# A change to a kernel

A Trainium2 kernel in Tile. Each change is traced through the code before it is run; then its result is given, and at the end why.

## The inputs

From the reference program:

~~~python
D_MODEL = 2048
BATCH = 1
SEQ = 256
DEPTH = 1
DEC_BATCH = 8
DEC_SEQ = 4
PAST_LEN = 2048
PAGE_SIZE = 128
D_CONV = D_MODEL // 2
CONV_A_WIDTH = 3
N_HEADS = 8
HEAD_DIM = 128
D_GDN = N_HEADS * HEAD_DIM
GDN_CONV_WIDTH = 4
CHUNK = 64
D_FF = 4 * D_MODEL
ALPHA = (2 * DEPTH) ** 0.25
BETA_INIT = (8 * DEPTH) ** -0.25
LN_EPS = 1e-5
NORM_EPS = 1e-6
SPLITS = (D_CONV, D_CONV, D_CONV, D_GDN, D_GDN, D_GDN, D_GDN, N_HEADS, N_HEADS, D_MODEL, D_MODEL)
D_PROJ = sum(SPLITS)
kernel_name = 'hybrid_shortconv_gdn_deepnorm_step'
_drawn_inputs = setup_inputs
def setup_inputs(seed: int = 0) -> dict:
    key = jax.random.key(seed)
    ks = jax.random.split(key, 24)
    f32 = jnp.float32
    nrm = lambda k, shape, s: jax.random.normal(k, shape, f32) * s
    col_scale = jnp.concatenate([
        jnp.ones((2 * D_CONV,), f32), jnp.full((D_CONV,), BETA_INIT, f32),
        jnp.ones((2 * D_GDN,), f32), jnp.full((D_GDN,), BETA_INIT, f32),
        jnp.ones((D_GDN + 2 * N_HEADS + 2 * D_MODEL,), f32)])
    dt = jnp.exp(jax.random.uniform(ks[5], (DEPTH, N_HEADS), f32, np.log(1e-3), np.log(1e-1)))
    return {
        'x_prompt': nrm(ks[0], (BATCH, SEQ, D_MODEL), 1.0),
        'x_sample': nrm(ks[1], (DEC_BATCH, DEC_SEQ, D_MODEL), 1.0),
        'state_conv_a': nrm(ks[2], (DEPTH, DEC_BATCH, CONV_A_WIDTH - 1, D_CONV), 1.0),
        'state_gdn_conv': nrm(ks[3], (DEPTH, DEC_BATCH, GDN_CONV_WIDTH - 1, 3 * D_GDN), 1.0),
        'state_gdn': nrm(ks[4], (DEPTH, DEC_BATCH, N_HEADS, HEAD_DIM, HEAD_DIM), 0.1),
        'w_in': nrm(ks[6], (DEPTH, D_MODEL, D_PROJ), D_MODEL ** -0.5) * col_scale,
        'conv_a_w': nrm(ks[7], (DEPTH, CONV_A_WIDTH, D_CONV), CONV_A_WIDTH ** -0.5),
        'gdn_conv_w': nrm(ks[8], (DEPTH, GDN_CONV_WIDTH, 3 * D_GDN), GDN_CONV_WIDTH ** -0.5),
        'a_log': jnp.log(jax.random.uniform(ks[9], (DEPTH, N_HEADS), f32, 1.0, 16.0)),
        'dt_bias': dt + jnp.log(-jnp.expm1(-dt)),
        'gdn_norm_w': 1.0 + nrm(ks[10], (DEPTH, HEAD_DIM), 0.02),
        'w_a_out': nrm(ks[11], (DEPTH, D_CONV, D_MODEL), BETA_INIT * D_CONV ** -0.5),
        'w_b_out': nrm(ks[12], (DEPTH, D_GDN, D_MODEL), BETA_INIT * D_GDN ** -0.5),
        'w_o': nrm(ks[13], (DEPTH, D_MODEL, D_MODEL), BETA_INIT * D_MODEL ** -0.5),
        'ln1_g': 1.0 + nrm(ks[14], (DEPTH, D_MODEL), 0.02),
        'ln1_b': nrm(ks[15], (DEPTH, D_MODEL), 0.02),
        'w_up': nrm(ks[16], (DEPTH, D_MODEL, D_FF), BETA_INIT * D_MODEL ** -0.5),
        'w_down': nrm(ks[17], (DEPTH, D_FF, D_MODEL), BETA_INIT * D_FF ** -0.5),
        'ln2_g': 1.0 + nrm(ks[18], (DEPTH, D_MODEL), 0.02),
        'ln2_b': nrm(ks[19], (DEPTH, D_MODEL), 0.02),
    }
def setup_inputs(seed=0):
    import zlib
    import numpy as np
    out = dict(_drawn_inputs(seed))
    spreads = {}
    factors = {'gdn_norm_w': 32.5, 'ln1_g': 7.372, 'ln1_b': 7.294, 'ln2_g': 8.091, 'ln2_b': 8.28}
    for name, (base, spread) in spreads.items():
        noise = np.random.default_rng([zlib.crc32(name.encode()), seed]).standard_normal(out[name].shape)
        drawn = base * np.exp(spread * noise) if base else spread * noise
        out[name] = __import__('jax').numpy.asarray(drawn.astype(out[name].dtype))
    for name, factor in factors.items():
        out[name] = (out[name] * factor).astype(out[name].dtype)
    return out
~~~

## The kernel

This version passes the check below. Parts that the changes do not touch are left out, as marked.

~~~python
from contextlib import ExitStack
import numpy as np
import concourse.bass as bass
import concourse.tile as tile
from concourse import mybir
from concourse._compat import with_exitstack
F32 = mybir.dt.float32
F32R = mybir.dt.float32r
I32 = mybir.dt.int32
AF = mybir.ActivationFunctionType
ALU = mybir.AluOpType
PSUM = bass.MemoryType.PSUM
P = 128
D = 2048
NP_ = 256
NS = 32
NT = NP_ + NS
NX = NT + 2
KT = D // P
H = 8
DFF = 8192
ALPHA = 2.0 ** 0.25
# ... lines 23 to 27 left out
GW = 256
KB = 4
AHEAD = 3
def _constants():
    k = np.arange(P)[:, None]
    m = np.arange(P)[None, :]
# ... lines 34 to 41 stand in the diff
    i = np.arange(64)[None, :]
    f["lc"] = (k % 64) <= i
    f["mbias"] = np.where((k % 64) <= i, 0.0, -1e30)
# ... lines 45 to 52 left out
    same = k // 4 == m // 4
# ... lines 54 to 81 left out
def hybrid_kernel(ctx: ExitStack, tc: tile.TileContext, A):
    nc = tc.nc
    ctx.enter_context(tc.manual_schedule())
    def pool(name, bufs=1, **kw):
        return ctx.enter_context(tc.tile_pool(name=name, bufs=bufs, **kw))
    cp = pool("cp")
    wp = pool("wp", 4)
# ... lines 89 to 93 left out
    def nm(s):
        counter[0] += 1
        return f"{s}{counter[0]}"
    def gtile():
        n = nm("g")
        return gp.tile([P, 512], F32, tag="g", name=n)
    def bc(ap, n):
        sh = list(ap.shape)
        return ap.unsqueeze(len(sh)).to_broadcast(sh + [n])
    def bmid(ap, n):
        sh = list(ap.shape)
        return ap.unsqueeze(1).to_broadcast([sh[0], n] + sh[1:])
    act, dve, pe, gps, sp = nc.scalar, nc.vector, nc.tensor, nc.gpsimd, nc.sync
    def tt(out, a, b, op):
        dve.tensor_tensor(out=out, in0=a, in1=b, op=op)
    def stt(out, a, s, b, o0, o1):
        dve.scalar_tensor_tensor(out=out, in0=a, scalar=s, in1=b, op0=o0, op1=o1)
    MUL, ADD, SUB, MIN, MAX = ALU.mult, ALU.add, ALU.subtract, ALU.min, ALU.max
    w_in = A["w_in"][0]
    blocks = []
    def add_group(W, col0, row0, nk, acts, evac, width=NT):
        gi = dict(W=W, col0=col0, acts=acts, evac=evac, width=width)
        for j in range(nk // KB):
# ... lines 117 to 122 stand in the diff
        if i >= len(blocks):
            return
        gi, r0, k0, _, _ = blocks[i]
        t = wp.tile([P, KB, GW], F32, tag="raw", name=nm("raw"))
# ... lines 127 to 141 stand in the diff
            gi["ps"] = acp.tile([P, 2, 512], F32, tag="acc", name=nm("acc"))
        ps = gi["ps"]
        h, l = his.pop(i), los.pop(i)
        ah, al = gi["acts"]()
        n = gi["width"]
        for k in range(KB):
            for t in range(2):
                o = ps[:, t, 0:n]
                wh = h[:, k, t * P:(t + 1) * P]
                wl = l[:, k, t * P:(t + 1) * P]
                xh_, xl_ = ah[:, k0 + k, 0:n], al[:, k0 + k, 0:n]
                st = first and k == 0
                en = last and k == KB - 1
# ... lines 155 to 160 stand in the diff
    cf = cp.tile([P, CF.shape[1]], F32, name="cf")
    ci = cp.tile([P, CI.shape[1]], I32, name="ci")
    def cst(n):
        a, b = CF_AT[n]
        return cf[:, a:b]
    def msk(n):
        a, b = CI_AT[n]
        return ci[:, a:b]
    ident = cst("ident")
    ones = cst("ones")
    xh = xp.tile([P, KT, NT], F32R, tag="XH", name="xh")
    xl = xp.tile([P, KT, NT], F32R, tag="XL", name="xl")
    ao = ap_.tile([P, 2, H, NT], F32, tag="ao", name="ao")
    a_f, o_f = ao[:, 0], ao[:, 1]
    hw = cp.tile([P, 24, 28], F32, name="hw")
    hwa = cp.tile([P, 8, 19], F32, name="hwa")
    lnp = cp.tile([P, 33], F32, name="lnp")
    wbar = cp.tile([P, KT, 16], F32, name="wbar")
    wba = cp.tile([P, KT, 32], F32R, name="wba")
    arow = cp.tile([P, 2, 8], F32, name="arow")
    epsc = cp.tile([P, 3], F32, name="epsc")
    stB = cp.tile([P, 24, 27], F32, name="stB")
    stA = cp.tile([P, 8, 18], F32, name="stA")
    gd = {}
    acts_x = lambda: (xh, xl)
# ... lines 186 to 197 stand in the diff
                act.copy(pad[:, 3:259], ps[:, t, 0:NP_])
                act.copy(sm[:, :, 3:7], ps[:, t, NP_:NT].rearrange("p (b s) -> p b s", s=4))
                c = cv[:, 0:312]
# ... lines 201 to 224 stand in the diff
        for sec, c0 in ((1, C_K), (0, C_Q), (2, C_V)):
            for p in range(2):
                add_group(w_in, c0 + 512 * G + GW * p, 0, KT, acts_x, conv_evac(sec, G, p))
        mark["kqv_end", G] = len(blocks)
    def h_evac(p):
        def f(ps):
            hs = gd["pool"].tile([P, 2, NT], F32, tag="hs", name=nm("hs"))
            act.copy(hs, ps[:, :, 0:NT])
            gd["hs"] = hs
        return [f]
# ... lines 235 to 242 stand in the diff
            tt(pc[:, :, 2:258], ps[:, :, 0:NP_], hs[:, :, 0:NP_], MUL)
            for t in range(2):
                sm = pc[:, t, 258:306].rearrange("p (b s) -> p b s", s=6)
# ... lines 246 to 248 left out
        def f2(ps):
            pc, cc = gd["pc"], gd["cc"]
            for t in range(2):
                ti = 2 * p + t
                c = cc[:, t, 0:304]
                dve.tensor_scalar(out=c, in0=pc[:, t, 0:304], scalar1=hwa[:, ti, 16:17], scalar2=None, op0=MUL)
                for j in range(1, 3):
                    stt(c, pc[:, t, j:j + 304], hwa[:, ti, 16 + j:17 + j], c, MUL, ADD)
                gps.tensor_copy(stA[:, ti, :].rearrange("p (g j) -> p g j", j=2),
                                pc[:, t, 256:310].rearrange("p (g s) -> p g s", s=6)[:, :, 0:2])
# ... lines 259 to 284 left out
    ph = {}
# ... lines 286 to 311 left out
    def wo_evac(p):
# ... lines 313 to 346 left out
        def sums(ps):
# ... lines 348 to 351 left out
            else:
                s2 = ph["pool"].tile([P, 2, NT], F32, tag="sg", name=nm("sq"), bufs=2)
# ... lines 354 to 356 left out
        def both(*fs):
            def f(ps):
                for g in fs:
                    g(ps)
            return f
        if p == 0:
# ... lines 363 to 369 stand in the diff
        for t, u in ((s1, da), (s2, qa)):
            pe.matmul(t[:, 0:NT], ones, u[:, 0, :], start=True, stop=False)
            pe.matmul(t[:, 0:NT], ones, u[:, 1, :], start=False, stop=True)
# ... lines 373 to 376 left out
        act.activation(va, va, AF.Sqrt, bias=epsc[:, 0:1])
        dve.reciprocal(out=av, in_=va)
        stt(nb, dm, -1.0, av, MUL, MUL)
# ... lines 380 to 385 stand in the diff
            t = ph["pool"].tile([P, 2, NT], F32, tag="yt", name=nm("x1"), bufs=2)
            tt(t, ph["dh"][:, q, 0:NT], ph["dl"][:, q, 0:NT], ADD)
            tt(t, t, bmid(av, 2), MUL)
# ... lines 389 to 399 stand in the diff
            if p == 0:
                ph["hh"] = xp.tile([P, KT, NT], F32R, tag="XH", name=nm("hh"))
                ph["hl"] = xp.tile([P, KT, NT], F32R, tag="XL", name=nm("hl"))
# ... lines 403 to 406 left out
            act.copy(w, ps[:, :, NT:NX])
            tt(q, ps[:, :, 0:NT], bmid(av, 2), MUL)
            for u in range(2):
# ... lines 410 to 418 stand in the diff
            tt(a, a, ps[:, :, 0:NT], ADD)
        if c == 3:
            return [f, lambda ps: out_tiles(p)]
        return [f]
    def out_tiles(p):
# ... lines 424 to 430 left out
        g1, g2 = gtile(), gtile()
# ... lines 432 to 464 left out
    for c in range(4):
        for p in range(8):
            add_group(A["w_up"][0], 2048 * c + GW * p, 0, KT, lambda: (ph["dh"], ph["dl"]), up_evac(c, p), NX)
        if c == 3:
            mark["down3"] = len(blocks)
        for p in range(8):
# ... lines 471 to 476 stand in the diff
    sp.dma_start(cf[:, 0:128], A["cf"][:, 0:128])
    for i in range(4):
        c = slice(512 * i, 512 * i + 512)
# ... lines 480 to 495 left out
    sp.dma_start(arow[:, 0, :], A["a_log"].to_broadcast([P, 8]))
    sp.dma_start(arow[:, 1, :], A["dt_bias"].to_broadcast([P, 8]))
# ... lines 498 to 512 stand in the diff
            for u in range(12):
                t = 12 * q + u
                pe.transpose(g[:, u * 28:u * 28 + 28], hwr[:, t * P:(t + 1) * P], ident[0:28, 0:28])
# ... lines 516 to 521 left out
        act.copy(lnp, g[:, 160:193])
        act.copy(wba[:, :, 0:16], wbar)
        tt(wba[:, :, 16:32], wbar, wba[:, :, 0:16], SUB)
# ... lines 525 to 540 stand in the diff
        u = cp.tile([P, 3, 8], F32, name="gu")
        e = cp.tile([P, 3, 8], F32, name="ge")
        w = cp.tile([P, 3, 8], F32, name="gw")
# ... lines 544 to 554 left out
        g2 = cp.tile([P, 2, 8, 2], F32, name="g2")
        tt(g2, bc(g[:, 0:2, :], 2), cst("hmask").unsqueeze(1).unsqueeze(1).to_broadcast([P, 2, 8, 2]), MUL)
        gm = cp.tile([P, 8, 8], F32, name="gm")
        tt(gm, bmid(g[:, 2, :], 8), bc(cst("bm3"), 8), MUL)
        yield
# ... lines 560 to 763 stand in the diff
        vns = T([P, P], "vns")
        act.mul(vns, pv_[:, 0:P], sc[:, 1:2])
        tt(vm, bmid(vns, 8), bc(cst("bmask"), P), MUL)
        yield
        po = gtile()
# ... lines 769 to 838 stand in the diff
        yield
        for hh in range(4):
# ... lines 841 to 850 left out
    def states():
        for q in range(6):
            pt = gtile()
# ... lines 854 to 861 left out
        for q in range(2):
            pt = gtile()
# ... lines 864 to 866 left out
            act.copy(st[0:18, 0:512], pt[0:18, :])
            c = slice(512 * q, 512 * q + 512)
            gps.dma_start(A["new_conv_a_prompt"][0, 0, :, c], st[0:2, 0:512])
# ... lines 870 to 907 stand in the diff
                for _ in sgen:
                    pass
# ... lines 910 to 915 stand in the diff
            gcm.__exit__(None, None, None)
            p3 = pool("p3")
            ph["pool"] = p3
# ... lines 919 to 928 left out
        if i == mark["down3"]:
            ph["gb"] = ph["pool"].tile([P, 2, D], F32, tag="R3", name="gb2")
# ... lines 931 to 938 stand in the diff
    final()
_INS = ['x_prompt', 'x_sample', 'state_conv_a', 'state_gdn_conv', 'state_gdn', 'w_in', 'conv_a_w', 'gdn_conv_w',
# ... lines 941 to 962 left out
~~~

## The check

Each version is built for the chip and then run in the instruction-level simulator with its race detector on. The run must end, and the outputs must be finite and agree with the reference within bounds. A version can fail by a data race, a semaphore race, a deadlock, NaN or inf, wrong values, a read of memory that it has not written, or a refusal by the build. The simulator fills memory that was never written with NaN and refuses most reads of bytes that still belong to an earlier tile. Tile gives a tile its slot at its first write; tiles of one tag take their slots in the order in which the code first writes them, while other ready work may be reordered; a deadlock over slots is found when the kernel is built.

## Change 1, to the kernel above

~~~diff
--- before.py
+++ after.py
@@ -34,8 +34,6 @@
     f = {}
     f["ident"] = k == m
     f["lcum"] = (k <= m) & (k // 64 == m // 64)
-    ms = m ^ 64
-    f["lswap"] = (k <= ms) & (k // 64 == ms // 64)
     f["lrem"] = (k > m) & (k // 64 == m // 64)
     f["ones"] = np.ones((P, P))
     f["hm"] = k // 64 == m // 64
@@ -117,6 +115,7 @@
             blocks.append((gi, row0 + j * KB * P, j * KB, j == 0, j == nk // KB - 1))
     raw, his, los = {}, {}, {}
     due = {}
+    fill = []
     def at(i, f):
         due.setdefault(i, []).append(f)
     def load(i):
@@ -127,15 +126,14 @@
         sp.dma_start(t, gi["W"][r0:r0 + KB * P, gi["col0"]:gi["col0"] + GW]
                      .rearrange("(k p) c -> p k c", p=P))
         raw[i] = t
-    def split(i):
-        if i >= len(blocks):
-            return
-        t = raw.pop(i)
-        h = wp.tile([P, KB, GW], F32R, tag="hi", name=nm("hi"))
-        l = wp.tile([P, KB, GW], F32R, tag="lo", name=nm("lo"))
-        act.copy(h, t)
-        tt(l, t, h, SUB)
-        his[i], los[i] = h, l
+    def split_hi(i):
+        if i < len(blocks):
+            his[i] = wp.tile([P, KB, GW], F32R, tag="hi", name=nm("hi"))
+            act.copy(his[i], raw[i])
+    def split_lo(i):
+        if i < len(blocks):
+            los[i] = wp.tile([P, KB, GW], F32R, tag="lo", name=nm("lo"))
+            tt(los[i], raw.pop(i), his[i], SUB)
     def matmuls(i):
         gi, r0, k0, first, last = blocks[i]
         if first:
@@ -155,6 +153,8 @@
                 pe.matmul(o, wh, xh_, start=st, stop=False)
                 pe.matmul(o, wh, xl_, start=False, stop=False)
                 pe.matmul(o, wl, xh_, start=False, stop=en)
+                if fill:
+                    fill.pop(0)()
         if last:
             for n, f in enumerate(gi["evac"]):
                 at(i + 1 + n, lambda f=f: f(ps))
@@ -186,12 +186,14 @@
     hooks = {}
     def conv_evac(sec, G, p):
         def piece(t):
+            hh = 2 * p + t
+            ti = sec * 8 + 4 * G + hh
+            tl = {}
             def f(ps):
                 gpool = gd["pool"]
-                hh = 2 * p + t
-                ti = sec * 8 + 4 * G + hh
-                pad = gpool.tile([P, 320], F32, tag="pad", name=nm("pad"), bufs=2)
-                cv = gpool.tile([P, 320], F32, tag="cv", name=nm("cv"), bufs=2)
+                w1 = gpool.tile([P, 640], F32, tag="w1", name=nm("w1"), bufs=2)
+                pad, cv = w1[:, 0:320], w1[:, 320:640]
+                tl["cv"] = cv
                 sm = pad[:, 259:315].rearrange("p (b s) -> p b s", s=7)
                 gps.memset(pad[:, 0:3], 0.0)
                 gps.tensor_copy(sm[:, :, 0:3], hw[:, ti, 0:24].rearrange("p (b j) -> p b j", j=3))
@@ -201,24 +203,26 @@
                 dve.tensor_scalar(out=c, in0=pad[:, 0:312], scalar1=hw[:, ti, 24:25], scalar2=None, op0=MUL)
                 for j in range(1, 4):
                     stt(c, pad[:, j:j + 312], hw[:, ti, 24 + j:25 + j], c, MUL, ADD)
+                gps.tensor_copy(stB[:, ti, :].rearrange("p (g j) -> p g j", j=3),
+                                pad[:, 256:319].rearrange("p (g s) -> p g s", s=7)[:, :, 0:3])
+            def f2(ps):
+                cv = tl["cv"]
                 cs = cv[:, 259:315].rearrange("p (b s) -> p b s", s=7)[:, :, 0:4]
                 if sec == 2:
-                    v = gd["v", G]
-                    act.activation(v[:, hh, :], cv[:, 0:NP_], AF.Silu)
+                    act.activation(gd["v", G][:, hh // 2, :, hh % 2, :],
+                                   cv[:, 0:NP_].rearrange("p (c x) -> p c x", c=4), AF.Silu)
                     act.activation(gd["vs", G][:, hh], cs, AF.Silu)
                 else:
-                    dst = gd["kq", G][:, hh].rearrange("p (b s) c -> p b s c", b=2)
-                    src = cv[:, 0:NP_].rearrange("p (b s c) -> p b s c", b=2, s=2)
-                    if sec == 1:
-                        dst = dst[:, :, 0:4:3, :]
-                    else:
-                        dst = dst[:, :, 1:3, :]
-                    act.activation(dst, src, AF.Silu)
+                    side_ = hh % 2 if sec == 1 else 1 - hh % 2
+                    act.activation(gd["kq", G][:, hh, :, side_, :],
+                                   cv[:, 0:NP_].rearrange("p (c x) -> p c x", c=4), AF.Silu)
                     act.activation(gd["kqs", G][:, 1 - sec, hh], cs, AF.Silu)
-                gps.tensor_copy(stB[:, ti, :].rearrange("p (g j) -> p g j", j=3),
-                                pad[:, 256:319].rearrange("p (g s) -> p g s", s=7)[:, :, 0:3])
-            return f
-        return [piece(0), piece(1)]
+            return f, f2
+        (a0, a1), (b0, b1) = piece(0), piece(1)
+        def last(ps):
+            a1(ps)
+            b1(ps)
+        return [a0, b0, last]
     mark = {}
     for G in range(2):
         mark["kqv", G] = len(blocks)
@@ -235,8 +239,8 @@
     def gc_evac(p):
         def f(ps):
             pool_ = gd["pool"]
-            pc = pool_.tile([P, 2, 312], F32, tag="pc", name=nm("pc"), bufs=1)
-            cc = pool_.tile([P, 2, 312], F32, tag="cc", name=nm("cc"), bufs=1)
+            pc, cc = (pool_.tile([P, 640], F32, tag="w1", name=nm("w1"), bufs=2).rearrange("p (t c) -> p t c", t=2)
+                      for _ in range(2))
             gd["pc"], gd["cc"] = pc, cc
             hs = gd["hs"]
             gps.memset(pc[:, :, 0:2], 0.0)
@@ -363,7 +367,7 @@
             return [resid, shift, both(scaled, sums)]
         if p < 7:
             return [resid, both(scaled, sums)]
-        return [both(resid, scaled, sums), norms]
+        return [both(resid, scaled, sums), lambda ps: None, norms]
     def norms(ps):
         qa, da = ph["qa"], ph["da"]
         s1, s2 = gtile(), gtile()
@@ -380,6 +384,7 @@
         act.mul(lnp[:, 16:32], lnp[:, 16:32], ALPHA)
         ph["acc"] = ph["pool"].tile([P, KT, NT], F32, tag="R1", name="acc")
     def residual1(p):
+        tl = {}
         def f():
             _, _, av, nb = ph["ln"]
             q = slice(2 * p, 2 * p + 2)
@@ -389,11 +394,17 @@
             for u in range(2):
                 k = 2 * p + u
                 stt(t[:, u, :], nb, lnp[:, k:k + 1], t[:, u, :], MUL, ADD)
-                act.activation(ph["acc"][:, k, :], t[:, u, :], AF.Identity, bias=lnp[:, 16 + k:17 + k], scale=ALPHA)
-        return f
+            tl["t"] = t
+        def f2():
+            for u in range(2):
+                k = 2 * p + u
+                act.activation(ph["acc"][:, k, :], tl["t"][:, u, :], AF.Identity, bias=lnp[:, 16 + k:17 + k],
+                               scale=ALPHA)
+        return f, f2
     for p in range(8):
         add_group(A["w_o"][0], GW * p, 0, KT, lambda: (ph["mh"], ph["ml"]), wo_evac(p))
     def up_evac(c, p):
+        tl = {}
         def f(ps):
             pl = ph["pool"]
             _, _, av, nb = ph["ln"]
@@ -410,9 +421,12 @@
                 stt(q[:, u, :], nb, w[:, u, 0:1], q[:, u, :], MUL, ADD)
                 act.activation(r[:, u, :], q[:, u, :], AF.Relu, bias=w[:, u, 1:2])
             tt(q, r, r, MUL)
-            act.copy(ph["hh"][:, s, :], q)
-            tt(ph["hl"][:, s, :], q, ph["hh"][:, s, :], SUB)
-        return [f]
+            tl["q"] = q
+        def f2(ps):
+            s = slice(2 * p, 2 * p + 2)
+            act.copy(ph["hh"][:, s, :], tl["q"])
+            tt(ph["hl"][:, s, :], tl["q"], ph["hh"][:, s, :], SUB)
+        return [f, f2]
     def down_evac(c, p):
         def f(ps):
             a = ph["acc"][:, 2 * p:2 * p + 2, :]
@@ -471,6 +485,11 @@
             add_group(A["w_down"][0], GW * p, 2048 * c, KT, lambda: (ph["hh"], ph["hl"]), down_evac(c, p))
     tx_cm = tc.tile_pool(name="tx", bufs=1)
     tx = tx_cm.__enter__()
+    warm = tx.tile([P, P], F32, name="warm")
+    dve.memset(warm, 0.0)
+    wps = gtile()
+    for _ in range(16):
+        pe.matmul(wps[:, 0:P], warm, warm, start=True, stop=True)
     xr = [tx.tile([P, 3, 512], F32, name=f"xr{i}") for i in range(4)]
     xpr = A["x_prompt"][0].rearrange("(b p) f -> p b f", p=P)
     xsr = A["x_sample"].rearrange("b t f -> (b t) f")
@@ -498,15 +517,14 @@
     gps.memset(epsc[:, 0:1], LN_EPS)
     gps.memset(epsc[:, 1:2], NORM_EPS)
     gps.memset(epsc[:, 2:3], 1.28e-10)
-    def x_tiles(i):
-        for kk in range(4):
-            k = 4 * i + kk
-            g = gtile()
-            for b in range(2):
-                pe.transpose(g[:, b * P:(b + 1) * P], xr[i][:, b, kk * P:(kk + 1) * P], ident)
-            pe.transpose(g[:, NP_:NT], xr[i][0:NS, 2, kk * P:(kk + 1) * P], ident[0:NS, 0:NS])
-            act.copy(xh[:, k, :], g[:, 0:NT])
-            tt(xl[:, k, :], g[:, 0:NT], xh[:, k, :], SUB)
+    def x_tile(k):
+        i, kk = k // 4, k % 4
+        g = gtile()
+        for b in range(2):
+            pe.transpose(g[:, b * P:(b + 1) * P], xr[i][:, b, kk * P:(kk + 1) * P], ident)
+        pe.transpose(g[:, NP_:NT], xr[i][0:NS, 2, kk * P:(kk + 1) * P], ident[0:NS, 0:NS])
+        act.copy(xh[:, k, :], g[:, 0:NT])
+        tt(xl[:, k, :], g[:, 0:NT], xh[:, k, :], SUB)
     def hist_tiles():
         for q in range(2):
             g = gtile()
@@ -525,16 +543,21 @@
     G_ = {}
     def gates():
         gb = gtile()
+        for u, xx in enumerate((xh, xl)):
+            for k in range(KT):
+                pe.matmul(gb[0:32, 0:NT], wba[:, k, :], xx[:, k, :],
+                          start=(k == 0 and u == 0), stop=(k == KT - 1 and u == 1))
+            yield
+        ba = gd["pool"].tile([P, 2, NT], F32, tag="hs", name="ba")[0:32, 0, :]
+        act.copy(ba, gb[0:32, 0:NT])
+        yield
+        gt = gtile()
         for t, c in enumerate((0, 128, 160)):
-            for k in range(KT):
-                for u, xx in enumerate((xh, xl)):
-                    pe.matmul(gb[:, t * 32:t * 32 + 32], xx[:, k, c:c + P], wba[:, k, :],
-                              start=(k == 0 and u == 0), stop=(k == KT - 1 and u == 1))
-            yield
-        ba = cp.tile([P, 3, 32], F32, name="ba")
+            pe.transpose(gt[:, t * 32:t * 32 + 32], ba[:, c:c + P], ident[0:32, 0:32])
+        bt = cp.tile([P, 3, 32], F32, name="bt")
         bs = cp.tile([P, 3, 16], F32, name="bs")
-        act.copy(ba, gb[:, 0:96].rearrange("p (t c) -> p t c", c=32))
-        tt(bs, ba[:, :, 0:16], ba[:, :, 16:32], ADD)
+        act.copy(bt, gt[:, 0:96].rearrange("p (t c) -> p t c", c=32))
+        tt(bs, bt[:, :, 0:16], bt[:, :, 16:32], ADD)
         be = cp.tile([P, 3, 2, 8], F32, name="be")
         beta, g = be[:, :, 0, :], be[:, :, 1, :]
         act.activation(beta, bs[:, :, 0:8], AF.Sigmoid)
@@ -560,204 +583,218 @@
         q = gtile()
         gp_ = g[:, 0:2, :]
         pe.matmul(q[:, 0:16], cst("lcum"), gp_, start=True, stop=True)
-        pe.matmul(q[:, 16:32], cst("lswap"), gp_, start=True, stop=True)
-        pe.matmul(q[:, 32:48], cst("lrem"), gp_, start=True, stop=True)
-        pe.matmul(q[:, 48:80], ones, g2.rearrange("p a b c -> p (a b c)"), start=True, stop=True)
-        pe.matmul(q[:, 80:144], ones, gm.rearrange("p a b -> p (a b)"), start=True, stop=True)
-        pe.matmul(q[:, 144:152], cst("lcums"), g[:, 2, :], start=True, stop=True)
-        pe.matmul(q[:, 152:160], cst("lrems"), g[:, 2, :], start=True, stop=True)
-        pe.matmul(q[:, 160:176], cst("lsp"), be[:, 2, :, :], start=True, stop=True)
-        ge = cp.tile([P, 144], F32, name="gexp")
-        ngc = cp.tile([P, 2, 8], F32, name="ngc")
-        neg = cp.tile([P, 2, 8], F32, name="neg")
-        act.activation(ge, q[:, 0:144], AF.Exp)
-        act.mul(ngc, q[:, 0:16].rearrange("p (b h) -> p b h", b=2), -1.0)
-        act.mul(neg, ge[:, 0:16].rearrange("p (b h) -> p b h", b=2), -1.0)
+        pe.matmul(q[:, 16:32], cst("lrem"), gp_, start=True, stop=True)
+        pe.matmul(q[:, 32:64], ones, g2.rearrange("p a b c -> p (a b c)"), start=True, stop=True)
+        pe.matmul(q[:, 64:128], ones, gm.rearrange("p a b -> p (a b)"), start=True, stop=True)
+        pe.matmul(q[:, 128:136], cst("lcums"), g[:, 2, :], start=True, stop=True)
+        pe.matmul(q[:, 136:144], cst("lrems"), g[:, 2, :], start=True, stop=True)
+        pe.matmul(q[:, 144:160], cst("lsp"), be[:, 2, :, :], start=True, stop=True)
+        ge = cp.tile([P, 96], F32, name="gexp")
+        qt = cp.tile([P, 6, 2, 8], F32, name="qt")
+        act.activation(qt[:, 0:2], q[:, 0:32].rearrange("p (q b h) -> p q b h", q=2, b=2), AF.Exp)
+        act.activation(ge, q[:, 32:128], AF.Exp)
+        act.mul(qt[:, 2], q[:, 0:16].rearrange("p (b h) -> p b h", b=2), -1.0)
+        act.mul(qt[:, 3], qt[:, 0], -1.0)
+        act.copy(qt[:, 4:6], be[:, 0:2].rearrange("p b q h -> p q b h"))
+        gpt = cp.tile([P, 6, 4, 4], F32, name="gpt")
+        gsw = cp.tile([P, 4, 4], F32, name="gsw")
+        qv = qt.rearrange("p q b (r a) -> p a q b r", a=2)
+        gv = gpt.rearrange("p q (b s) r -> p s q b r", s=2)
+        gw = gsw.rearrange("p (b s) r -> p s b r", s=2)
+        for half in range(2):
+            src = slice(64 * half, 64 * half + 64)
+            for par in range(2):
+                gps.tensor_copy(gv[64 * par:64 * par + 64, half], qv[src, par])
+                gps.tensor_copy(gw[64 - 64 * par:128 - 64 * par, half], qv[src, par, 0])
         s4 = cp.tile([P, 4, 8], F32, name="s4")
         s1 = cp.tile([P, 4, 2], F32, name="s1")
-        tt(s4, q[:, 144:176].rearrange("p (q h) -> p q h", h=8), bmid(cst("sel"), 4), MUL)
+        tt(s4, q[:, 128:160].rearrange("p (q h) -> p q h", h=8), bmid(cst("sel"), 4), MUL)
         dve.tensor_reduce(out=s1.rearrange("p a b -> p (a b)"), in_=s4.rearrange("p q (g h) -> p (q g) h", h=4),
                           axis=mybir.AxisListType.X, op=ADD)
         sx = cp.tile([P, 4, 2], F32, name="sx")
         act.activation(sx[:, 0:2, :], s1[:, 0:2, :], AF.Exp)
         dve.tensor_scalar(out=sx[:, 2, :], in0=sx[:, 0, :], scalar1=-1.0, scalar2=None, op0=MUL)
         dve.tensor_scalar(out=sx[:, 3, :], in0=s1[:, 0, :], scalar1=-1.0, scalar2=None, op0=MUL)
-        G_.update(beta=beta, g=g, ngc=ngc, neg=neg,
-                  eg=ge[:, 0:16].rearrange("p (b h) -> p b h", b=2),
-                  egs=ge[:, 16:32].rearrange("p (b h) -> p b h", b=2),
-                  kd=ge[:, 32:48].rearrange("p (b h) -> p b h", b=2),
-                  egl=ge[:, 48:80].rearrange("p (b h c) -> p b h c", b=2, c=2),
-                  egls=ge[:, 80:144].rearrange("p (b h) -> p b h", b=8),
+        G_.update(eg=gpt[:, 0], kd=gpt[:, 1], ngc=gpt[:, 2], neg=gpt[:, 3], beta=gpt[:, 4], g=gpt[:, 5], egs=gsw,
+                  egl=ge[:, 0:32].rearrange("p (b h c) -> p b h c", b=2, c=2),
+                  egls=ge[:, 32:96].rearrange("p (b h) -> p b h", b=8),
                   s_g=s1[:, 3, :], s_beta=s1[:, 2, :], s_eg=sx[:, 0, :], s_kd=sx[:, 1, :],
                   s_neg=sx[:, 2, :], s_ngc=sx[:, 3, :])
         yield
     def gdn(G):
         pl = gd["pool"]
         hs = slice(4 * G, 4 * G + 4)
+        pr = slice(2 * G, 2 * G + 2)
         kq, kqs, vf, vfs = gd["kq", G], gd["kqs", G], gd["v", G], gd["vs", G]
         S0 = pl.tile([P, 4, 8, P], F32, tag="S0", name=nm("S0"))
         for hh in range(4):
             gps.dma_start(S0[:, hh], A["state_gdn"][0, :, 4 * G + hh].rearrange("b d e -> d b e"))
         def T(shape, tag):
             return pl.tile(shape, F32, tag=tag, name=nm(tag))
-        kqf = kq.rearrange("p h (b s) c -> p (h b) s c", b=2)
-        def seg(hh, blk, s):
-            return kq[:, hh, 4 * blk + s, :]
-        sq = T([P, 8, 4, 64], "b8")
-        sqs = T([P, 2, 128], "sqs")
-        gl = T([P, 2, 4, 64], "gl")
-        act.activation(sq[:, :, 0:2, :], kqf[:, :, 0:4:3, :], AF.Square)
-        act.activation(sq[:, :, 2, :], kqf[:, :, 2, :], AF.Square)
-        act.activation(sq[:, :, 3, :], kqf[:, :, 1, :], AF.Square)
-        act.activation(sqs, kqs.rearrange("p s h b t -> p s (h b t)"), AF.Square)
-        tt(gl, bc(G_["g"][:, 0:2, hs], 64),
-           cst("lc").unsqueeze(1).unsqueeze(1).to_broadcast([P, 2, 4, 64]), MUL)
-        yield
-        gs, gr = gtile(), gtile()
-        for hh in range(4):
-            for blk in range(2):
-                c = blk * 4 + hh
-                pe.matmul(gs[:, c:c + 1], sq[:, hh * 2 + blk, 0:2, :].rearrange("p s c -> p (s c)"), ones[:, 0:1], start=True, stop=True)
-                pe.matmul(gs[:, 8 + c:9 + c], sq[:, hh * 2 + blk, 2:4, :].rearrange("p s c -> p (s c)"), ones[:, 0:1], start=True, stop=True)
-        for s in range(2):
-            pe.matmul(gs[:, 16 + s:17 + s], sqs[:, s], ones[:, 0:1], start=True, stop=True)
-        pe.matmul(gr, cst("hm"), gl.rearrange("p b h c -> p (b h c)"), start=True, stop=True)
+        def qc(ap):
+            return ap.rearrange("p c r -> p (c r)")
+        b8 = T([P, 2112], "b8")
+        vm = b8[:, 0:1024].rearrange("p (b c) -> p b c", b=8)
+        Es, Ts, Xs, junk = (b8[:, 1024 + P * u:1152 + P * u] for u in range(4))
+        kqm = b8[:, 1536:2112]
+        U128 = T([P, 8, P], "U128")
+        aT = T([P, 8, P], "aT")
+        gps.memset(kqm, 0.0)
+        for z in (U128, aT):
+            gps.memset(z, 0.0)
+        gl = T([P, 4, 2, 64], "gl")
         ss = T([P, 18], "ss")
+        red = T([P, 4, 4], "red")
+        kdec = T([P, 4, 2, P], "kdec")
+        kst, qst = (kqs[:, u].rearrange("p h b t -> p (h b t)") for u in range(2))
+        rows = (slice(0, 64), slice(64, 128))
+        for c in range(4):
+            kt = gtile()
+            kv = kt.rearrange("p (h c) -> p h c", h=4)
+            for hh in range(4):
+                pe.transpose(kv[:, hh, :], kq[:, hh, c].rearrange("p s x -> p (s x)"), ident)
+            s2 = b8[:, 512 * (c % 2):512 * (c % 2) + 512].rearrange("p (h c) -> p h c", h=4)
+            act.activation(s2, kv, AF.Square)
+            for par in range(2):
+                act.copy(kdec[rows[par], c], kv[rows[par], par::2, :])
+            dve.tensor_reduce(out=red[:, c, :], in_=s2, axis=mybir.AxisListType.X, op=ADD)
+            if c % 2:
+                yield
+        tt(gl, bc(G_["g"][:, :, pr], 64),
+           cst("lc").unsqueeze(1).unsqueeze(1).to_broadcast([P, 4, 2, 64]), MUL)
+        ssv = ss[:, 0:16].rearrange("p (a c r) -> p a c r", a=2, c=4)
+        for par in range(2):
+            act.copy(ssv[rows[par], 0], red[rows[par], :, par::2])
+            act.copy(ssv[rows[par], 1], red[rows[par], :, 1 - par::2])
+        sp2 = gtile()
+        pe.transpose(sp2[:, 0:128], kst, ident)
+        pe.transpose(sp2[:, 128:256], qst, ident)
+        kds = T([P, P], "kds")
+        act.copy(kds, sp2[:, 0:128])
+        for u in range(2):
+            act.activation(junk, sp2[:, u * P:u * P + P], AF.Square, accum_out=ss[:, 16 + u:17 + u])
+        yield
+        gr = gtile()
+        pe.matmul(gr, cst("hm"), gl.rearrange("p c r x -> p (c r x)"), start=True, stop=True)
         nr = T([P, 18], "nr")
         rn = T([P, 18], "rn")
-        act.copy(ss, gs[:, 0:18])
         act.activation(nr, ss, AF.Sqrt, bias=epsc[:, 1:2])
         dve.reciprocal(out=rn, in_=nr)
-        rk = rn[:, 0:8].rearrange("p (b h) -> p b h", b=2)
-        nk = nr[:, 0:8].rearrange("p (b h) -> p b h", b=2)
-        kdr = T([P, 2, 4], "kdr")
-        brk = T([P, 2, 4], "brk")
-        nbr = T([P, 2, 4], "nbr")
-        tt(kdr, G_["kd"][:, :, hs], rk, MUL)
-        tt(brk, G_["beta"][:, 0:2, hs], rk, MUL)
+        rk = rn[:, 0:8].rearrange("p (c r) -> p c r", c=4)
+        kdr = T([P, 4, 2], "kdr")
+        brk = T([P, 4, 2], "brk")
+        nbr = T([P, 4, 2], "nbr")
+        tt(kdr, G_["kd"][:, :, pr], rk, MUL)
+        tt(brk, G_["beta"][:, :, pr], rk, MUL)
         stt(nbr, brk, -1.0, rk, MUL, MUL)
         sc = T([P, 4], "sc")
         srk, snk = rn[:, 16:17], nr[:, 16:17]
         tt(sc[:, 0:1], G_["s_kd"][:, G:G + 1], srk, MUL)
         tt(sc[:, 1:2], G_["s_beta"][:, G:G + 1], srk, MUL)
         stt(sc[:, 2:3], sc[:, 1:2], -1.0, srk, MUL, MUL)
-        E = T([P, 2, 4, 64], "E")
-        tt(E, gr.rearrange("p (b h c) -> p b h c", b=2, h=4), bc(G_["ngc"][:, :, hs], 64), ADD)
-        Ef = E.rearrange("p b h c -> p (b h) c")
+        E = T([P, 4, 2, 64], "E")
+        tt(E, gr.rearrange("p (c r x) -> p c r x", c=4, r=2), bc(G_["ngc"][:, :, pr], 64), ADD)
+        Ef = E.rearrange("p c r x -> p (c r) x")
         tt(Ef, Ef, bmid(cst("mbias"), 8), ADD)
+        yield
         act.activation(Ef, Ef, AF.Exp)
-        kdec = T([P, 2, 4, P], "kdec")
-        yield
-        for blk in range(2):
-            for half in range(2):
-                kt = gtile()
-                r = slice(64 * half, 64 * half + 64)
-                for hh in range(4):
-                    pe.transpose(kt[:, hh * P:(hh + 1) * P],
-                                 kq[:, hh, 4 * blk + 2 * half:4 * blk + 2 * half + 2, :]
-                                 .rearrange("p s c -> p (s c)"), ident)
-                tt(kdec[r, blk], kt[r].rearrange("p (h c) -> p h c", h=4), bc(kdr[r, blk, :], P), MUL)
+        act.mul(kds, kds, sc[:, 0:1])
+        kdf = kdec.rearrange("p c r x -> p (c r) x")
+        tt(kdf, kdf, bc(qc(kdr), P), MUL)
         yield
         kkp, kqp = gtile(), gtile()
-        for blk in range(2):
+        for c in range(4):
             for hh in range(4):
-                for half in range(2):
-                    r = slice(64 * half, 64 * half + 64)
-                    c = slice((blk * 4 + hh) * 64, (blk * 4 + hh) * 64 + 64)
-                    ks_ = seg(hh, blk, 3 * half)
-                    pe.matmul(kkp[r, c], ks_, ks_, start=True, stop=True)
-                    pe.matmul(kqp[r, c], ks_, seg(hh, blk, 1 + half), start=True, stop=True)
+                par = hh % 2
+                q = (c * 2 + hh // 2) * 64
+                ks_ = kq[:, hh, c, par, :]
+                pe.matmul(kkp[rows[par], q:q + 64], ks_, ks_, start=True, stop=True)
+                pe.matmul(kqp[rows[par], q:q + 64], ks_, kq[:, hh, c, 1 - par, :], start=True, stop=True)
         nM = T([P, 8, 64], "gl")
-        b8 = T([P, 2048], "b8")
-        vm = b8[:, 0:1024].rearrange("p (b c) -> p b c", b=8)
-        Es, Ts, Xs, junk = (b8[:, 1024 + P * u:1152 + P * u] for u in range(4))
-        kss = b8[:, 1536:1792].rearrange("p (s n t) -> p s n t", s=2, t=4)
         xt = T([P, 2, 8, 64], "xt")
         X, Tm = xt[:, 0], xt[:, 1]
-        aT = T([P, 8, 64], "aT")
         U = T([P, 8, 64], "U")
-        tt(nM, Ef, bc(nbr.rearrange("p b h -> p (b h)"), 64), MUL)
+        tt(nM, Ef, bc(qc(nbr), 64), MUL)
         tt(nM, kkp.rearrange("p (q c) -> p q c", c=64), nM, MUL)
-        tt(aT, Ef, bc(rn[:, 0:8], 64), MUL)
-        tt(aT, kqp.rearrange("p (q c) -> p q c", c=64), aT, MUL)
+        tt(Ef, Ef, bc(rn[:, 0:8], 64), MUL)
+        for par in range(2):
+            tt(aT[rows[par], :, 64 - 64 * par:128 - 64 * par],
+               kqp[rows[par]].rearrange("p (q c) -> p q c", c=64), Ef[rows[par]], MUL)
         yield
         tt(U, nM, bmid(cst("mask1"), 8), MUL)
         tt(U, U, bmid(cst("i64"), 8), ADD)
         Uf, Tf = U.rearrange("p q c -> p (q c)"), Tm.rearrange("p q c -> p (q c)")
         dve.transpose(out=Tf, in_=Uf)
-        vt = [gtile(), gtile()]
-        for blk in range(2):
-            for hh in range(4):
-                pe.transpose(vt[blk][:, hh * P:(hh + 1) * P], vf[:, hh, blk * P:(blk + 1) * P], ident)
-        v = T([P, 2, 4, P], "v")
-        for blk in range(2):
-            tt(v[:, blk], vt[blk].rearrange("p (h c) -> p h c", h=4), bc(nk[:, blk, :], P), MUL)
-        yield
-        sp1, sp2 = gtile(), gtile()
-        kst, qst = (kqs[:, u].rearrange("p h b t -> p (h b t)") for u in range(2))
+        kso = T([P, 2, P], "kso")
+        pk = gtile()
+        def states_of(hh):
+            for u in range(2):
+                gps.tensor_copy(kqm[:, 32 * u:32 * u + 544].rearrange("p (b x) -> p b x", x=68)[:, :, 0:4],
+                                kqs[:, u, hh])
+            o = pk[64 * (hh % 2):64 * (hh % 2) + 64, (hh // 2) * P:(hh // 2) * P + P]
+            for b in range(8):
+                pe.matmul(o, kqm[:, 64 * b:64 * b + 64], S0[:, hh, b, :], start=(b == 0), stop=(b == 7))
+            for u in range(2):
+                act.copy(kso[32 * hh:32 * hh + 32, u, :], o[32 * u:32 * u + 32, :])
+        def pairs(out, a, b):
+            for q in range(8):
+                for par in range(2):
+                    r = rows[par]
+                    pe.matmul(out[r, q * 64:q * 64 + 64], a[r, q, :], b[r, q, :], start=True, stop=True)
+        yield
+        for s in (2, 4, 8, 16, 32):
+            px = gtile()
+            pairs(px, nM, Tm)
+            act.copy(X, px.rearrange("p (q c) -> p q c", c=64))
+            yield
+            pq = gtile()
+            pairs(pq, X, U)
+            dve.copy_predicated(U, bmid(msk(s), 8), pq.rearrange("p (q c) -> p q c", c=64))
+            if s < 32:
+                dve.transpose(out=Tf, in_=Uf)
+            if s > 2:
+                states_of({4: 0, 8: 1, 16: 2, 32: 3}[s])
+            yield
+        for par in range(2):
+            act.copy(U128[rows[par], :, 64 * par:64 * par + 64], U[rows[par]])
+        while cur[0] < mark["kqv_end", G] + 3:
+            yield
+        sp1 = gtile()
         pe.matmul(sp1[:, 0:128], kst, kst, start=True, stop=True)
         pe.matmul(sp1[:, 128:256], kst, qst, start=True, stop=True)
         pe.matmul(sp1[:, 256:384], G_["s_g"][:, G:G + 1].to_broadcast([P, P]), cst("l4"), start=True, stop=True)
-        pe.transpose(sp2[:, 0:128], kst, ident)
-        pe.transpose(sp2[:, 128:256], vfs.rearrange("p h b t -> p (h b t)"), ident)
+        pe.transpose(sp1[:, 384:512], vfs.rearrange("p h b t -> p (h b t)"), ident)
         nMs = T([P, P], "nMs")
         aTs = T([P, P], "aTs")
         Us = T([P, P], "Us")
         stt(Es, sp1[:, 256:384], G_["s_ngc"][:, G:G + 1], cst("mbias4"), ADD, ADD)
         act.activation(Es, Es, AF.Exp)
-        kds = T([P, P], "kds")
         vs = T([P, P], "vs")
-        act.mul(kds, sp2[:, 0:128], sc[:, 0:1])
-        act.mul(vs, sp2[:, 128:256], snk)
+        act.mul(vs, sp1[:, 384:512], snk)
         stt(nMs, sp1[:, 0:128], sc[:, 2:3], Es, MUL, MUL)
         stt(aTs, sp1[:, 128:256], srk, Es, MUL, MUL)
         tt(Us, nMs, cst("mask1s"), MUL)
         tt(Us, Us, ident, ADD)
         dve.transpose(out=Ts, in_=Us)
         yield
-        def pairs(out, a, b):
-            for q in range(8):
-                for half in range(2):
-                    r = slice(64 * half, 64 * half + 64)
-                    pe.matmul(out[r, q * 64:q * 64 + 64], a[r, q, :], b[r, q, :], start=True, stop=True)
-        for s in (2, 4, 8, 16, 32):
-            px = gtile()
-            pairs(px, nM, Tm)
-            if s == 2:
-                pxs = gtile()
-                pe.matmul(pxs[:, 0:P], nMs, Ts, start=True, stop=True)
-            act.copy(X, px.rearrange("p (q c) -> p q c", c=64))
-            if s == 2:
-                act.copy(Xs, pxs[:, 0:P])
-            yield
-            pq = gtile()
-            pairs(pq, X, U)
-            if s == 2:
-                pqs = gtile()
-                pe.matmul(pqs[:, 0:P], Xs, Us, start=True, stop=True)
-            dve.copy_predicated(U, bmid(msk(s), 8), pq.rearrange("p (q c) -> p q c", c=64))
-            if s < 32:
-                dve.transpose(out=Tf, in_=Uf)
-            if s == 2:
-                dve.copy_predicated(Us, msk("s"), pqs[:, 0:P])
-            yield
-        for j in range(2):
-            pk = gtile()
-            for hh in range(2):
-                for b in range(8):
-                    c = (hh * 8 + b) * 8
-                    pe.matmul(pk[:, c:c + 8], S0[:, 2 * j + hh, b, :],
-                              kqs[:, :, 2 * j + hh, b, :], start=True, stop=True)
-            pv = pk[:, 0:128].rearrange("p (n s t) -> p n s t", s=2, t=4)
-            for s in range(2):
-                act.copy(kss[:, s, 16 * j:16 * j + 16, :], pv[:, :, s, :])
-            yield
-        pt = gtile()
-        for s in range(2):
-            pe.transpose(pt[:, s * P:(s + 1) * P], kss[:, s].rearrange("p n t -> p (n t)"), ident)
+        v = T([P, 4, 2, P], "v")
+        for u in range(2):
+            vt = gtile()
+            for w in range(4):
+                pe.transpose(vt[:, w * P:(w + 1) * P], vf[:, w % 2, 2 * u + w // 2].rearrange("p a x -> p (a x)"), ident)
+            tt(v[:, 2 * u:2 * u + 2].rearrange("p c r x -> p (c r) x"), vt.rearrange("p (q x) -> p q x", q=4),
+               bc(nr[:, 4 * u:4 * u + 4], P), MUL)
+        yield
+        pxs = gtile()
+        pe.matmul(pxs[:, 0:P], nMs, Ts, start=True, stop=True)
+        act.copy(Xs, pxs[:, 0:P])
         osm = T([P, P], "osm")
-        stt(vs, pt[:, 0:P], G_["s_neg"][:, G:G + 1], vs, MUL, ADD)
-        act.mul(osm, pt[:, P:2 * P], G_["s_eg"][:, G:G + 1])
+        stt(vs, kso[:, 0, :], G_["s_neg"][:, G:G + 1], vs, MUL, ADD)
+        act.mul(osm, kso[:, 1, :], G_["s_eg"][:, G:G + 1])
+        yield
+        pqs = gtile()
+        pe.matmul(pqs[:, 0:P], Xs, Us, start=True, stop=True)
+        dve.copy_predicated(Us, msk("s"), pqs[:, 0:P])
         yield
         pv_ = gtile()
         pe.matmul(pv_[:, 0:P], Us, vs, start=True, stop=True)
@@ -769,70 +806,70 @@
         pe.matmul(po[:, 0:P], aTs, vns, start=True, stop=True)
         tt(osm, osm, po[:, 0:P], ADD)
         S = T([P, 4, P], "E")
-        o = T([P, 2, 4, P], "xt")
-        snew = 0
+        o = T([P, 4, 2, P], "xt")
         for c in range(4):
             blk, half = c // 2, c % 2
-            hp = slice(64 * half, 64 * half + 64)
-            op = slice(64 - 64 * half, 128 - 64 * half)
             if c:
-                p1 = gtile()
+                p1 = gtile().rearrange("p (h x) -> p h x", h=4)
                 for hh in range(4):
-                    pe.matmul(p1[:, hh * P:(hh + 1) * P],
-                              kq[:, hh, 4 * blk + 2 * half:4 * blk + 2 * half + 2, :]
-                              .rearrange("p s c -> p (s c)"), S[:, hh, :],
+                    pe.matmul(p1[:, hh, :], kq[:, hh, c].rearrange("p s x -> p (s x)"), S[:, hh, :],
                               start=True, stop=True)
                 for hh in range(4):
-                    stt(v[hp, blk, hh, :], p1[hp, hh * P:(hh + 1) * P], G_["neg"][hp, blk, 4 * G + hh:4 * G + hh + 1],
-                        v[hp, blk, hh, :], MUL, ADD)
-                tt(o[op, blk], p1[op].rearrange("p (h c) -> p h c", h=4), bc(G_["egs"][op, blk, hs], P), MUL)
+                    r = rows[hh % 2]
+                    stt(v[r, c, hh // 2, :], p1[r, hh, :], G_["neg"][r, c, 2 * G + hh // 2:2 * G + hh // 2 + 1],
+                        v[r, c, hh // 2, :], MUL, ADD)
+                for par in range(2):
+                    r = rows[1 - par]
+                    tt(o[r, c], p1[r, par::2, :], bc(G_["egs"][r, c, pr], P), MUL)
                 yield
             p2 = gtile()
+            for p in range(2):
+                pe.matmul(p2[:, p * P:(p + 1) * P], U128[:, 2 * c + p, :], v[:, c, p, :], start=True, stop=True)
+            tt(v[:, c], p2[:, 0:256].rearrange("p (r x) -> p r x", r=2), bc(brk[:, c, :], P), MUL)
+            yield
+            p3, p4 = [gtile()[:, 0:256].rearrange("p (h c) -> p h c", h=2) for _ in range(2)], gtile()
             for hh in range(4):
-                pe.matmul(p2[hp, hh * P:(hh + 1) * P], U[hp, blk * 4 + hh, :], v[hp, blk, hh, :],
+                r = rows[hh % 2]
+                pe.matmul(p3[hh % 2][:, hh // 2, :], kdec[r, c, hh // 2, :], v[r, c, hh // 2, :],
                           start=True, stop=True)
-            tt(v[hp, blk], p2[hp].rearrange("p (h c) -> p h c", h=4), bc(brk[hp, blk, :], P), MUL)
-            yield
-            p3, p4 = gtile(), gtile()
-            for hh in range(4):
-                pe.matmul(p3[:, hh * P:(hh + 1) * P], kdec[hp, blk, hh, :], v[hp, blk, hh, :],
-                          start=True, stop=True)
-            for hh in range(4):
-                pe.matmul(p4[op, hh * P:(hh + 1) * P], aT[hp, blk * 4 + hh, :], v[hp, blk, hh, :],
-                          start=True, stop=True)
+            for p in range(2):
+                pe.matmul(p4[:, p * P:(p + 1) * P], aT[:, 2 * c + p, :], v[:, c, p, :], start=True, stop=True)
+            p4v = p4[:, 0:256].rearrange("p (r x) -> p r x", r=2)
             if c == 0:
-                act.copy(S, p3.rearrange("p (h c) -> p h c", h=4))
-                act.copy(o[op, blk], p4[op].rearrange("p (h c) -> p h c", h=4))
+                for par in range(2):
+                    act.copy(S[:, par::2, :], p3[par])
+                act.copy(o[:, c], p4v)
             else:
                 for hh in range(4):
                     stt(S[:, hh, :], S[:, hh, :], G_["egl"][:, blk, 4 * G + hh, half:half + 1],
-                        p3[:, hh * P:(hh + 1) * P], MUL, ADD)
-                tt(o[op, blk], o[op, blk], p4[op].rearrange("p (h c) -> p h c", h=4), ADD)
+                        p3[hh % 2][:, hh // 2, :], MUL, ADD)
+                tt(o[:, c], o[:, c], p4v, ADD)
             yield
         gps.dma_start(A["new_gdn_prompt"][0, 0, hs].rearrange("h d e -> d h e"), S)
         so = T([P, 9], "so")
-        for blk in range(2):
-            for hh in range(4):
-                c = blk * 4 + hh
-                act.activation(junk, o[:, blk, hh, :], AF.Square, accum_out=so[:, c:c + 1])
+        of = o.rearrange("p c r x -> p (c r) x")
+        for q in range(8):
+            act.activation(junk, of[:, q, :], AF.Square, accum_out=so[:, q:q + 1])
         act.activation(junk, osm, AF.Square, accum_out=so[:, 8:9])
+        yield
         sq9 = T([P, 9], "sq9")
         act.mul(sq9[:, 0:8], ss[:, 8:16], 1.28e-4)
         act.mul(sq9[:, 8:9], ss[:, 17:18], 1.28e-4)
         stt(so, so, 1.0 / P, sq9, MUL, ADD)
         act.activation(so, so, AF.Sqrt, bias=epsc[:, 2:3])
         dve.reciprocal(out=so, in_=so)
-        of = o.rearrange("p b h c -> p (b h) c")
         tt(of, of, bc(so[:, 0:8], P), MUL)
         act.mul(osm, osm, so[:, 8:9])
         yield
-        for blk in range(2):
+        yield
+        for u in range(2):
             pt = gtile()
-            for hh in range(4):
-                pe.transpose(pt[:, hh * P:(hh + 1) * P], o[:, blk, hh, :], ident)
-            for half in range(2):
-                act.copy(o_f[:, hs, blk * P + 64 * half:blk * P + 64 * half + 64],
-                         pt.rearrange("p (h s c) -> p h s c", h=4, s=2)[:, :, 1 - half, :])
+            for w in range(4):
+                pe.transpose(pt[:, w * P:(w + 1) * P], of[:, 4 * u + w, :], ident)
+            pv = pt.rearrange("p (c r s x) -> p s c r x", c=2, r=2, s=2)
+            for par in range(2):
+                act.copy(o_f[:, 4 * G + par:4 * G + 4:2, P * u:P * u + P].rearrange("p r (c x) -> p c r x", c=2),
+                         pv[:, 1 - par])
         pt = gtile()
         pe.transpose(pt[:, 0:P], osm, ident)
         act.copy(o_f[:, hs, NP_:NT], pt[:, 0:P].rearrange("p (h t) -> p h t", h=4))
@@ -870,38 +907,54 @@
             gps.dma_start(A["new_conv_a_sample"][0].rearrange("b j c -> (b j) c")[:, c], st[2:18, 0:512])
             yield
     def side():
+        for _ in range(2):
+            yield
         yield from gates()
-        while cur[0] < mark["kqv_end", 0]:
-            yield
-        yield from gdn(0)
-        while cur[0] < mark["kqv_end", 1]:
-            yield
-        yield from gdn(1)
+        for G in range(2):
+            while cur[0] < mark["kqv", G] + 20:
+                yield
+            yield from gdn(G)
         while cur[0] < mark["z"]:
             yield
         yield from states()
     cur = [0]
-    x_tiles(0)
-    for i in range(AHEAD):
-        split(i)
+    for k in range(4):
+        x_tile(k)
+    his[0] = wp.tile([P, KB, GW], F32R, tag="hi", name=nm("hi"))
+    los[0] = wp.tile([P, KB, GW], F32R, tag="lo", name=nm("lo"))
+    t = raw.pop(0)
+    for k in range(0, KB, 2):
+        act.copy(his[0][:, k:k + 2], t[:, k:k + 2])
+        tt(los[0][:, k:k + 2], t[:, k:k + 2], his[0][:, k:k + 2], SUB)
+    load(4)
+    for i in range(3):
+        fill.extend(lambda k=k: x_tile(k) for k in range(4 * i + 4, 4 * i + 8))
+        matmuls(i)
+        split_hi(i + 1)
+        split_lo(i + 1)
+        load(i + 5)
+    for i in range(4, AHEAD + 3):
+        split_hi(i)
+        split_lo(i)
+        load(i + 4)
     sgen = side()
     gcm = None
     for p in range(8):
-        at(mark["up"] + 7 + 3 * p, residual1(p))
-    for i in range(len(blocks)):
+        for n, f in enumerate(residual1(p)):
+            at(mark["up"] + 6 + 4 * p + n, f)
+    for i in range(3, len(blocks)):
         cur[0] = i
-        if i in (1, 2, 3):
-            x_tiles(i)
-        if i == 3:
+        split_hi(i + AHEAD)
+        if i == 4:
             hist_tiles()
             tx_cm.__exit__(None, None, None)
             gcm = tc.tile_pool(name="gdn", bufs=1)
             gpool = gcm.__enter__()
             gd["pool"] = gpool
             for G in range(2):
-                gd["kq", G] = gpool.tile([P, 4, 8, 64], F32, tag="kq", name=f"kq{G}", bufs=2)
+                gd["kq", G] = gpool.tile([P, 4, 4, 2, 64], F32, tag="kq", name=f"kq{G}", bufs=2)
                 gd["kqs", G] = gpool.tile([P, 2, 4, 8, 4], F32, tag="kqs", name=f"kqs{G}", bufs=2)
-                gd["v", G] = gpool.tile([P, 4, NP_], F32, tag="vf", name=f"vf{G}")
+                gd["v", G] = gpool.tile([P, 2, 4, 2, 64], F32, tag="vf", name=f"vf{G}")
                 gd["vs", G] = gpool.tile([P, 4, 8, 4], F32, tag="vfs", name=f"vfs{G}")
         if i > 3 and sgen:
             if i == mark["merge"]:
@@ -910,6 +963,7 @@
                 sgen = None
             else:
                 next(sgen, None)
+        split_lo(i + AHEAD)
         for f in due.pop(i, ()):
             f()
         if i == mark["merge"]:
@@ -931,8 +985,7 @@
             act.dma_start(ph["gb"][:, 0, :], A["ln2_g"].to_broadcast([P, D]))
             act.dma_start(ph["gb"][:, 1, :], A["ln2_b"].to_broadcast([P, D]))
         matmuls(i)
-        split(i + AHEAD)
-        load(i + AHEAD + 1)
+        load(i + AHEAD + 4)
     for i in sorted(due):
         for f in due[i]:
             f()
~~~

### Trace

1. Hunks in order:
- Constants: `lswap` leaves `CF`.
- Split: `split_hi`/`split_lo` replace `split`, on tags raw/hi/lo of `wp` (4 slots each).
- `fill` puts `x_tile` calls inside `matmuls`.
- `conv_evac`: three callbacks, tag `w1` (2 slots), new `kq`/`v` layouts. `gc_evac` shares `w1`.
- `norms` one block later; `residual1` and `up_evac` in two parts.
- `warm` plus 16 matmuls into a g bank.
- `gates`: 32-row product, `ba` on tag `hs`, new `qt`, `gpt`, `gsw`.
- `gdn`: chunk/parity layout, `U128`, wide `aT`, `kqm`, `kso`, long-lived `pk`.
- Driver: prologue for blocks 0–2, loop from 3, loads at i+7.

2. Slots of `wp`. The old driver loaded i+4 from i=0, so raw 0–3 are preloaded (that line is left out). Raw 0 is popped, then `load(4)`. Trips 0–2 split 1,2,3 and load 5,6,7; the next loop splits 4,5 and loads 8,9. Main trip 3 splits 6, runs block 3, loads 10: raw live is 7–10, four. hi holds 3,4,5,6, four, and slot 2 is past its last matmul. Middle trip 50: hi 50–53, raw 54–57. At the end `if i < len(blocks)` guards the splits and `load` returns. Counts fit.

3. Is `xh` written before `matmuls` reads it? Block 0 reads k 0–3, made by `for k in range(4): x_tile(k)`. `matmuls(0)` has 8 inner trips and pops 4 fills, k 4–7, for block 1; block 2's fills end at 15. `k=k` binds each. The transposes use g banks, not the acc banks, so no open group is cleared. Closed.

4. Block 3 ends group 0 and schedules its evac at 4. At i=4 `hist_tiles`, then the gdn pool and `gd["kq", G]`, come before `due.pop`. `wba` is ready before gates starts at i=6.

5. Evac timing. The second part runs at last block+3, before that trip's matmuls; the acc pair after next starts at +5. `w1` holds two tiles until +3, and the next group's evac starts at +5. For `gc`, 640 columns give `[P,2,320]`; reads reach 306, all written from 0:2, 2:258 and 258:306. `pad` reads reach 315, also written.

6. Gates. `gb[0:32, 0:NT]` accumulates 32 matmuls; rows 0–15 are w-hi, 16–31 w-lo. Transposes at 0, 128, 160 give `[128,32]` each, as the old slices did. `ba` takes `hs` at i=8, long before `h_evac`. Columns of q: 16+16+32+64+8+8+16 = 160; `ge` takes 32:128 (96), `s4` takes 128:160. `qv` gives head 2r+a and `gv` chunk 2b+s: for half 1, par 0, rows 64–127 go to rows 0–63 at chunks 1 and 3. This GpSimd copy changes partitions. May it? The Trainium skill's GPSIMD page describes each core working on its own 16 partitions for ordinary compute, but states no equal-start rule for a copy. Starts are 0 and 64. This stays a small open risk. `qt` comes from ScalarE, so no Pool-to-Pool read arises. `gsw` puts parity par at rows[1-par], matching its readers.

7. Does `gdn(0)` start after K and Q? Q's last block is 15, evacs at 16–18, start at 20. Segments: 20–22 transposes and norms, 23 gr, 24 Exp, 25 kkp, 26 U, 27–36 doubling, 37 `sp1`, 38 `v`. V's last evac is at 26; the guard needs 27. `vf` has one slot: G=1's V first writes it at 45, after the read at 38; `vfs` is read at 37. `kq` and `kqs` have two slots. Closed.

8. Norms. `ssv[rows[par],0]` takes k of heads par::2 and `ssv[...,1]` the q of 1-par::2, where `side_` placed them. All 18 columns of `ss` are written before Sqrt: 16 here, two by `accum_out`.

9. Zeroed operands. `kqm` is memset; state columns land at 68b and 68b+32, inside block b (b=7: 476–479 and 508–511 of 448–511). The result row is 32u+4b+t, and `kso[32*hh...]` yields (h,b,t) order. `U128` and `aT` are memset whole, then filled block-diagonally and anti-diagonally; `p2` gives rows[par], `p4` rows[1-par], the o layout.

10. PSUM rows. `p3` uses K=64 on rows 0–63 or 64–127 with outputs on all 128 partitions. Would two row tiles share a bank? Two separate `gtile()`s, chosen by `hh % 2`, keep them apart. `pairs` keeps output quadrants equal to row halves, and `kkp` contracts over all 128 partitions. Within `pk` each 8-matmul group ends before the next `start`; a later start clears bits, not data.

11. Could `pk` deadlock? It is first written at s=4 and last read after s=32's `pq`. Six g tiles (px, pq for 8, 16, 32) are first written in between. The g pool's count is left out. With slots taken from whatever is free, px and pq release one by one and need one or two others. A strict rotation could block, and the printed rule states none. The peak elsewhere is three (two p3 and p4), with `pk` already dead. Not closed in full, but unlikely to fail.

12. Chunk loop. c=0 copies S and all of `o[:, c]`; c=1–3 write o from p1 on both halves, then add p4. `S` reuses tag E (512 floats), last read at 25; `o` reuses xt (1024), dead after doubling. The final pt splits as (c r s x), and `pv[:, 1-par]` goes to heads 4G+par+2r. Consistent with `so` and `ss[:, 8:16]`, both (c r).

13. MLP. Norms at up+2, first `up_evac` at up+4, residuals at up+6+4p and +7; the last ends at up+35, first down evac at up+36. Up p=7 writes hh 14,15 at up+33; down block 3 reads them at up+35. f2 precedes the next f, so held tiles are short-lived.

14. Space in the gdn pool: +1024 (`U128`), +512 (`aT`), +64 (`b8`), −1248 (pc, cc); `kso` replaces `sqs`. Growth is about 1.4 KB plus small cp tiles less 128 columns of cf. The total cannot be formed.

15. Weighing: no certain fault. The riskiest access is the long-held `pk`; next the shifting GpSimd copies and space. The forecast is a pass.

Verdict before the run: it passes the check (chance of passing: 79 in 100).

### Result

The version passed the check.

## Why change 1 passed

A near version failed with a data race:

~~~text
PsumBankConflict: PSUM bank conflict (core 0): PE WRITE(g254_2378) and the earlier PE WRITE(g254_2378) both use PSUM bank 4, partitions 0-31, and nothing orders them: the earlier instruction is PE instruction #1433 and engine PE is only synchronized with PE instructions through #1408. PSUM collision: two Tensor Engine matmuls from different row tiles (stationary operands at SBUF partitions 0 and 64, tiling mode 64x128) write the same PSUM bank quadrant (partitions 0-127 and 0-127) without ordering. The PE array runs different row tiles of one tiling mode concurrently; on trn2 this is NRT error 1004 (PSUM_COLLISION) at 4 or more fp32 columns per matmul and silently wrong sums at 1-2 columns.
[cut]
~~~

From that version to this one:

~~~diff
--- before.py
+++ after.py
@@ -828,8 +828,8 @@
             tt(v[:, c], p2[:, 0:256].rearrange("p (r x) -> p r x", r=2), bc(brk[:, c, :], P), MUL)
             yield
-            p3, p4 = gtile(), gtile()
+            p3, p4 = [gtile()[:, 0:256].rearrange("p (h c) -> p h c", h=2) for _ in range(2)], gtile()
             for hh in range(4):
                 r = rows[hh % 2]
-                pe.matmul(p3[:, hh * P:(hh + 1) * P], kdec[r, c, hh // 2, :], v[r, c, hh // 2, :],
+                pe.matmul(p3[hh % 2][:, hh // 2, :], kdec[r, c, hh // 2, :], v[r, c, hh // 2, :],
                           start=True, stop=True)
             for p in range(2):
@@ -837,10 +837,11 @@
             p4v = p4[:, 0:256].rearrange("p (r x) -> p r x", r=2)
             if c == 0:
-                act.copy(S, p3.rearrange("p (h c) -> p h c", h=4))
+                for par in range(2):
+                    act.copy(S[:, par::2, :], p3[par])
                 act.copy(o[:, c], p4v)
             else:
                 for hh in range(4):
                     stt(S[:, hh, :], S[:, hh, :], G_["egl"][:, blk, 4 * G + hh, half:half + 1],
-                        p3[:, hh * P:(hh + 1) * P], MUL, ADD)
+                        p3[hh % 2][:, hh // 2, :], MUL, ADD)
                 tt(o[:, c], o[:, c], p4v, ADD)
             yield
~~~

The easiest place to break is the state update in the chunk loop. The change stores heads by parity, so `kdec[r, c, hh // 2, :]` and `v[r, c, hh // 2, :]` with `r = rows[hh % 2]` contract over partitions 0–63 for even heads and 64–127 for odd ones. Each result still fills all 128 PSUM partitions. Before the change every head of a chunk used the same `hp`, so one bank saw one row tile.

The near version kept one `p3` for four heads. Its message reports two matmuls with stationary operands at partitions 0 and 64, mode 64x128, unordered in bank 4. It names only `g254_2378`; that this is `p3` is likely, from the shape and the differing lines. Here `p3[hh % 2][:, hh // 2, :]` draws on two `gtile()`s, so each bank gets one row tile, and both evacuations read by parity.

The rule that different row tiles of one tiling mode must not write one bank and quadrant unordered is in the message and on the Trainium skill's PSUM page. Elsewhere `pairs` sends its two halves to different quadrants, while `kkp`/`kqp` contract over all 128 partitions, and so do `p2` and `p4`, through the zero-padded `U128` and `aT`. On a chip the near version's fault would be error 1004, since each matmul writes 128 columns (not run).

The trace in hindsight. The forecast was right. Step 10 decided it: it asked whether two row tiles share a bank and closed that with the two `gtile()`s chosen by `hh % 2`. Step 15 nevertheless ranked `pk` as the riskiest access, although the near version failed at the row tiles.

Step 7 is false in "G=1's V first writes it at 45". V's first group is blocks 40–43, and `gd["v", G]` is written by the second parts inside `last`, three blocks after 43, at 46. The read at 38 still comes first.

The pass settles, for the build and simulator, the doubts on space, on holding `pk` over six g tiles, and on the partition-shifting GpSimd copies. Step 11 rested on the left-out g pool count, and step 2 on left-out preloads.

To carry over. When a relayout makes matmuls with 64-row operands, in one tiling mode, alternate between start partitions 0 and 64, check that the two row tiles write different PSUM banks or different quadrants, counting every output partition, or that something orders them.
